# A change to a kernel

A Trainium2 kernel in raw Bass. Each change is traced through the code before it is run; then its result is given, and at the end why.

## The inputs

From the reference program:

~~~python
D_MODEL = 1024
BATCH = 1
SEQ = 256
DEPTH = 2
HEAD_DIM = 64
N_MOBA_HEADS = D_MODEL // (2 * HEAD_DIM)
N_DSA_HEADS = D_MODEL // (2 * HEAD_DIM)
MOBA_WIDTH = N_MOBA_HEADS * HEAD_DIM
DSA_WIDTH = N_DSA_HEADS * HEAD_DIM
MIX_WIDTH = MOBA_WIDTH + DSA_WIDTH
ROPE_THETA = 500000.0
ROPE_DIM = HEAD_DIM // 4
MOBA_BLOCK = 256
MOBA_TOPK = 3
MOBA_Q_CHUNK = 32
N_IDX_HEADS = 8
IDX_DIM = 64
DSA_TOPK = 256
DSA_Q_CHUNK = 64
D_FF = 2816
CONV_WIDTH = 3
NORM_EPS = 1e-6
N_MOD = 6
PROJ_WIDTH = 3 * MOBA_WIDTH + 3 * DSA_WIDTH + N_IDX_HEADS * IDX_DIM + IDX_DIM + N_IDX_HEADS
GRID_W = 64
CTX_LEN = 256
EPS = 1e-6
ROPE_BASE = 10000.0
MLA_HEADS = 8
MLA_Q_RANK = D_MODEL // 4
MLA_KV_RANK = D_MODEL // 8
MLA_NOPE = 64
MLA_ROPE = 32
MLA_V = 64
MLA_IN = MLA_Q_RANK + MLA_KV_RANK + MLA_ROPE
MLA_SCALE = (MLA_NOPE + MLA_ROPE) ** -0.5
Q_BLOCK = 128
CONV_DIM = D_MODEL // 2
EVEN_IN = MLA_IN + 3 * CONV_DIM
EVEN_MIX = MLA_HEADS * MLA_V + CONV_DIM
ML_HEADS = 4
ML_CHUNK = 64
def setup_inputs(seed=0):
    out = dict(first_inputs(seed))
    for name, value in second_inputs(seed + 1).items():
        if name != "x":
            out[name + "_2"] = value
    return out
def setup_inputs(seed=0):
    import zlib
    import numpy as np
    out = dict(_drawn_inputs(seed))
    spreads = {}
    factors = {'g_post_mix': 3.967,
     'g_pre_ffn': 3.388,
     'b_conv': 4.233,
     'g_post_ffn': 4.332,
     'norm1_g_2': 4.593,
     'norm2_g_2': 46.176,
     'mla_q_norm_2': 32.005,
     'mla_kv_norm_2': 32.403,
     'mla_w_uq_2': 2.746,
     'mlstm_head_g_2': 64.0,
     'norm_f_g_2': 8.534}
    for name, (base, spread) in spreads.items():
        noise = np.random.default_rng([zlib.crc32(name.encode()), seed]).standard_normal(out[name].shape)
        drawn = base * np.exp(spread * noise) if base else spread * noise
        out[name] = __import__('jax').numpy.asarray(drawn.astype(out[name].dtype))
    for name, factor in factors.items():
        out[name] = (out[name] * factor).astype(out[name].dtype)
    return out
~~~

## The kernel

This version passes the check below. Parts that the changes do not touch are left out, as marked.

~~~python
from contextlib import ExitStack
import concourse.bass as bass
from concourse import mybir
F32 = mybir.dt.float32
F32R = mybir.dt.float32r
U32 = mybir.dt.uint32
ALU = mybir.AluOpType
ACT = mybir.ActivationFunctionType
AX = mybir.AxisListType.X
NEG = -1.0e30
GONE = -3.0e38
EPS = 1e-6
NSLOT = 9
CONSTS = {}
_at = 0
for _n, _w in (("id", 128), ("cm", 512), ("cmb", 512), ("one", 128), ("up", 128), ("lo", 128),
               ("cs1", 16), ("sn1", 16), ("cs2", 32), ("sn2", 32), ("io", 16)):
    CONSTS[_n] = (_at, _w)
    _at += _w
NCONST = _at
SLAB = NCONST + 4096 + 27648 + 8192 + 6144 + 4096 + 512 + 32 + 512 + 188
class Engine:
    def __init__(self, eng, sem, chain):
        self.eng, self.sem, self.chain = eng, sem, chain
        self.n = 0
        self.seen = {}
        self.open = False
    def wait(self, *deps):
        for d in deps:
            if d is None:
                continue
            if isinstance(d, list):
                self.wait(*d)
                continue
            key, sem, val = d
            if val > self.seen.get(key, 0):
                self.eng.wait_ge(sem, val)
                self.seen[key] = val
    def last(self):
        assert not self.open
        return (self.sem.name, self.sem, self.n)
    def __call__(self, f, *deps, sig=True, chain=None):
        self.wait(*deps)
        if (self.chain if chain is None else chain) and self.n:
            self.wait(self.last())
        ins = f(self.eng)
        self.open = not sig
        if sig:
            ins.then_inc(self.sem, 1)
            self.n += 1
            return self.last()
class Joined:
    def __init__(self, *parts):
        self.parts = parts
    def __getitem__(self, k):
        return next(p[k] for p in self.parts if k in p)
def program(nc, D, out):
    with ExitStack() as ctx:
        def sb(name, cols, dt=F32):
            return ctx.enter_context(nc.sbuf_tensor(name, [128, cols], dt))
        def sem(name):
            return ctx.enter_context(nc.semaphore(name))
        ctx.enter_context(nc.sbuf_tensor("slab", [128, SLAB], F32))
        base = [nc.sbuf_base - 4 * SLAB]
        def at(name, cols, dt=F32, where=None):
            a = base[0] if where is None else where
            if where is None:
                base[0] += 4 * cols
            return nc.alloc_sbuf_tensor_at(name, [128, cols], dt, offset=a), a
        C, _ = at("C", NCONST)
        X, _ = at("X", 4096)
        AR, ar_at = at("AR", 27648)
        HTt, ht_at = at("HT", 8192)
        MODt, _ = at("MOD", 6144)
        T, _ = at("T", 4096)
        SM, _ = at("SM", 512)
        CC, _ = at("CC", 32)
        BR, _ = at("BR", 512)
        WC, _ = at("WC", 188)
        HLR, _ = at("HLR", 12288, F32R, ar_at + 4 * 4096)
        HTR, _ = at("HTR", 8192, F32R, ht_at)
        GTR, _ = at("GTR", 11264, F32R, ar_at + 4 * 16384)
        PSt = ctx.enter_context(nc.psum_tensor("PS", [128, 4096], F32))
        PE = Engine(nc.tensor, sem("s_pe"), False)
        V = Engine(nc.vector, sem("s_v"), True)
        A = Engine(nc.scalar, sem("s_a"), True)
        G = Engine(nc.gpsimd, sem("s_g"), False)
        S = Engine(nc.sync, sem("s_s"), False)
        def cst(n):
            a, w = CONSTS[n]
            return C[:, a:a + w]
        ident = cst("id")
        def view(buf, a, *dims):
            n = 1
            for d in dims:
                n *= d
            v = buf[:, a:a + n]
            if len(dims) == 2:
                return v.rearrange("p (a b) -> p a b", b=dims[1])
            if len(dims) == 3:
                return v.rearrange("p (a b c) -> p a b c", b=dims[1], c=dims[2])
            return v
        Xt = view(X, 0, 4, 1024)
        HH_, HL_ = view(HTR, 0, 8, 512), view(HTR, 4096, 8, 512)
        MOD = view(MODt, 0, 6, 1024)
        BIG = 16384
        dsems = {}
        def dma(eng, name, dst, src, *deps):
            if name not in dsems:
                dsems[name] = [sem("d_" + name), 0]
            s = dsems[name]
            eng.wait(*deps)
            if s[1]:
                eng.wait(("d_" + name, s[0], s[1]))
            eng.eng.dma_start(dst, src).then_inc(s[0], 16)
            s[1] += 16
            return ("d_" + name, s[0], s[1])
        def fence(*engs):
            toks = [e.last() for e in (PE, V, A, G) if e.n]
            for e in engs:
                e.wait(*toks)
        bank_free = [[] for _ in range(8)]
        turn = [0]
        def bank():
            while bank_free[turn[0] % 8] is None:
                turn[0] += 1
            i = turn[0] % 8
            turn[0] += 1
            deps = bank_free[i]
            bank_free[i] = None
            return i, PSt[:, i * 512:(i + 1) * 512], deps
        def release(i, tok):
            bank_free[i] = [tok]
        RAWS = {0: AR[:, 0:2048], 1: AR[:, 2048:4096], 2: X[:, 2048:4096], 3: AR[:, 12288:14336],
                4: AR[:, 14336:16384]}
        raws = []
        ring_free = {}
        loads = [0]
        def load(src, nk, nw):
            i = raws[loads[0] % len(raws)]
            loads[0] += 1
            dst = view(RAWS[i], 0, nk, nw)
            deps = ring_free[i]
            assert deps is not None
            ring_free[i] = None
            tok = dma(S, f"w{i}", dst, src, deps)
            return i, dst, tok
        def unload(i, tok):
            ring_free[i] = [tok]
        hl_free = {}
        hls = []
        splits = [0]
        def set_rings(raw, hl, *deps):
            toks = [t for r in (ring_free, hl_free) for t in r.values()] + list(deps)
            raws[:], hls[:] = raw, hl
            loads[0] = splits[0] = 0
            ring_free.clear()
            hl_free.clear()
            for i in raw:
                ring_free[i] = toks
            for j in hl:
                hl_free[j] = toks
        def load_split(src, nk, nw):
            i, raw, tw = load(src, nk, nw)
            j = hls[splits[0] % len(hls)]
# ... lines 166 to 176 left out
        ready = []
        def ahead():
            while plan and len(ready) < len(hls) and hl_free[hls[splits[0] % len(hls)]] is not None:
                ready.append(load_split(*plan.pop(0)))
        def take_w(nk, nw):
            ahead()
            j, hi, lo, tw = ready.pop(0)
            assert tuple(hi.shape) == (128, nk, nw), (hi.shape, nk, nw)
            return j, hi, lo, tw
        def done_w(j, tok):
            hl_free[j] = [tok]
        def lin_reqs(w, nk, cols):
            wv = w.rearrange("(c p) n -> p c n", p=128)
            kk = min(nk, 4)
            return [(wv[:, k0:k0 + kk, c0:min(c0 + 512, cols[1])], kk, min(512, cols[1] - c0))
                    for c0 in range(cols[0], cols[1], 512) for k0 in range(0, nk, kk)]
        def up_reqs(l):
            ws = [D[n][l].rearrange("(c p) n -> p c n", p=128) for n in ("w_up_act", "w_up_lin")]
            return [(w[:, :, c0:c0 + 256], 8, 256) for c0 in range(0, 2816, 256) for w in ws]
        def down_reqs(l):
            wd = D["w_down"][l].rearrange("(c p) n -> p c n", p=128)
            return [(wd[:, c0:c0 + 2, :], 2, 1024) for c0 in range(0, 22, 2)]
        def conv_reqs():
            wv = D["even_w_in_2"][0].rearrange("(c p) n -> p c n", p=128)
            return [(wv[:, :, 416 + 512 * i + 128 * j:672 + 512 * i + 128 * j], 8, 256)
                    for j in (0, 2) for i in (1, 2, 0)]
        def key_reqs(l):
            wq = D["peer_w_q_2"][l].rearrange("(c p) n -> p c n", p=128)
            return [(wq[:, :, u * 128:u * 128 + 256], 8, 256) for u in range(0, 16, 2)]
        def mm3(bk, lh, ll, rh, rl, start, stop, sig):
            PE(lambda e: e.matmul(bk, lh, rh, start=start, stop=False), sig=False)
            PE(lambda e: e.matmul(bk, lh, rl, start=False, stop=False), sig=False)
            return PE(lambda e: e.matmul(bk, ll, rh, start=False, stop=stop), sig=sig)
        bg = []
        def fill(n=1):
            for _ in range(n):
                if bg:
                    bg.pop(0)()
        smn = [0]
        def sm(n):
            if smn[0] + n > 512:
                smn[0] = 0
            a = smn[0]
            smn[0] += n
            return SM[:, a:a + n]
        ev = [0]
        def evac(dst, src, *deps):
            ev[0] += 1
            if ev[0] % 2:
                return A(lambda e: e.activation(dst, src, ACT.Copy), *deps)
            return V(lambda e: e.tensor_copy(dst, src), *deps)
# ... lines 228 to 239 left out
        def mods(w, row0, jobs, A0):
# ... lines 241 to 243 left out
            used = []
            def first_half(j, outs, hh, kh):
                if hh == 0 and kh == 0:
                    for ci, dst, kind, gain in outs:
# ... lines 248 to 267 left out
                if kh == 1:
                    pieces[0] += 1
                    hold.append(used[:])
                    used.clear()
            def second_half(keep=0):
                if len(hold) <= keep:
                    return
# ... lines 275 to 302 left out
            return steps, last
        dum = CC[:, 24:25]
        V(lambda e: e.memset(dum, 1.0))
        A.wait(V.last())
        mod_free = [None] * 6
        def rstd(srcs, width, junk, *deps):
            n = len(srcs)
            ss, ms, sq, rs = sm(n), sm(n), sm(n), sm(n)
            A(lambda e: e.activation(dum, dum, ACT.Sqrt))
            A.wait(*deps)
            for i, s in enumerate(srcs):
                A(lambda e: e.activation(junk(i), s, ACT.Square, accum_out=ss[:, i:i + 1]), chain=(i == 0))
            V(lambda e: e.tensor_scalar(ms, ss, 1.0 / width, EPS, ALU.mult, ALU.add), A.last())
            A(lambda e: e.activation(sq, ms, ACT.Sqrt), V.last())
            V(lambda e: e.reciprocal(rs, sq), A.last())
            return rs
        def modnorm(H, tiles, modrow, mt):
            rs = rstd([Xt[:, t, :] for t in tiles], 1024, lambda i: H[:, tiles[i], :], V.last())
            toks = {}
            for i, t in enumerate(tiles):
                sh, sc = modrow(t)
                V(lambda e: e.scalar_tensor_tensor(out=H[:, t, :], in0=Xt[:, t, :], scalar=rs[:, i:i + 1],
                                                   in1=MOD[:, sc, :], op0=ALU.mult, op1=ALU.mult),
                  A.last(), mt[sc])
                toks[t] = (V if i % 2 else G)(
                    lambda e: e.tensor_tensor(H[:, t, :], H[:, t, :], MOD[:, sh, :], ALU.add), mt[sh], V.last())
            for i, t in enumerate(tiles):
                sh, sc = modrow(t)
                mod_free[sh] = mod_free[sc] = [toks[x] for x in tiles]
            return toks
        def turn4(dst, src, nchunk, *deps):
            toks = []
            for c0 in range(0, nchunk, 4):
                n = min(4, nchunk - c0)
                bi, bk, bd = bank()
                PE.wait(bd, *deps)
                for i in range(n):
                    tp = PE(lambda e: e.transpose(bk[:, i * 128:(i + 1) * 128],
                                                  src[:, (c0 + i) * 128:(c0 + i + 1) * 128], ident),
                            sig=(i == n - 1))
                tv = evac(dst(c0, n), bk[:, 0:n * 128].rearrange("p (a b) -> p a b", b=128), tp)
                release(bi, tv)
                toks.append(tv)
            return toks
        def turn4s(c_at, t, src, nchunk, *deps):
            toks = []
            for c0 in range(0, nchunk, 4):
                n = min(4, nchunk - c0)
                bi, bk, bd = bank()
                PE.wait(bd, *deps)
                for i in range(n):
                    tp = PE(lambda e: e.transpose(bk[:, i * 128:(i + 1) * 128],
                                                  src[:, (c0 + i) * 128:(c0 + i + 1) * 128], ident),
                            sig=(i == n - 1))
                b3 = bk[:, 0:n * 128].rearrange("p (a b) -> p a b", b=128)
                hi = HH_[:, c_at + c0:c_at + c0 + n, t * 128:(t + 1) * 128]
                lo = HL_[:, c_at + c0:c_at + c0 + n, t * 128:(t + 1) * 128]
                th = A(lambda e: e.activation(hi, b3, ACT.Copy), tp)
                tl = V(lambda e: e.tensor_tensor(lo, b3, hi.bitcast(F32), ALU.subtract), th)
                release(bi, tl)
                toks.append(tl)
            return toks
        def halves(kc, t):
            return HH_[:, kc, t * 128:(t + 1) * 128], HL_[:, kc, t * 128:(t + 1) * 128]
        def linear(w, nk, cols, tiles, lhs, take, *deps):
            wv = w.rearrange("(c p) n -> p c n", p=128)
            kk = min(nk, 4)
            PE.wait(*deps)
            for c0 in range(cols[0], cols[1], 512):
                n = min(512, cols[1] - c0)
                bs = [bank() for _ in tiles]
                outs = []
                for k0 in range(0, nk, kk):
                    j, hi, lo, tw = take_w(kk, n)
                    ahead()
                    PE.wait(tw)
                    for (bi, bk, bd), t in zip(bs, tiles):
                        PE.wait(bd)
                        for kc in range(kk):
                            lh, ll = lhs(k0 + kc, t)
                            tp = mm3(bk[:, 0:n], lh, ll, hi[:, kc, :], lo[:, kc, :], k0 + kc == 0,
                                     k0 + kc == nk - 1, kc == kk - 1)
                        if k0 + kk == nk:
                            outs.append((t, bi, bk, tp))
                    done_w(j, tp)
                    ahead()
                    if k0 + kk < nk:
                        fill()
                for t, bi, bk, tp in outs:
                    release(bi, take(t, c0, n, bk[:, 0:n], tp))
                fill()
        def pipeline(n, *stages):
            keep = {}
            for i in range(n + len(stages) - 1):
                for k, st in enumerate(stages):
                    if 0 <= i - k < n:
                        keep[i - k] = st(i - k) if k == 0 else st(i - k, keep[i - k])
        ACB = [AR[:, BIG + 10240 + 512 * i:BIG + 10752 + 512 * i] for i in range(2)]
        def mix_jobs(l):
            return [(1, [(0, 1, "scale", D["g_pre_mix"][l])]), (0, [(0, 0, "shift", None)]),
                    (2, [(0, 2, "gate", D["g_post_mix"][l])])]
        def start_bg(sm_):
            assert not bg
            bg.extend(sm_[0])
            return sm_[1]
        def flush():
            fill(len(bg))
        def first(l, mt):
# ... lines 411 to 414 left out
            H = view(T, 0, 2, 1024)
            th = modnorm(H, [0, 1], lambda t: (0, 1), mt)
            toks = []
            for t in range(2):
                toks += turn4s(0, t, H[:, t, :], 8, th[t])
            PR = view(AR, BIG, 2, 3656)
            linear(D["w_in"][l], 8, (0, 3656), [0, 1], halves,
                   lambda t, c0, n, bk, tp: evac(PR[:, t, c0:c0 + n], bk, tp), toks)
            flush()
            fence(PE, V, A)
            RT = view(T, 2048, 4, 256)
# ... lines 426 to 436 left out
            QT = view(HTt, 0, 4, 256)
            KT = view(HTt, 1024, 4, 256)
            QT2 = view(HTt, 2048, 4, 256)
            KT2 = view(HTt, 3072, 4, 256)
            QI = view(AR, BIG + 7312, 4, 256)
            KI = view(AR, BIG + 8336, 1, 256)
            KK = view(AR, BIG + 8592, 2, 128)
            SCO = view(AR, BIG + 8848, 2, 256)
            MSK = view(AR, BIG + 9360, 2, 256)
# ... lines 446 to 458 left out
            R = view(T, 2048, 8, 256)
# ... lines 460 to 463 left out
            for t in range(2):
# ... lines 465 to 491 left out
                V(lambda e: e.tensor_tensor(sc, sc, cst("cm")[:, t * 256:t * 256 + kw], ALU.add))
                def top64(t=t, sc=sc, kw=kw):
                    for r in range(8):
                        m8 = sm(8)
                        V(lambda e: e.max(m8, sc))
                        V(lambda e: e.match_replace(sc, m8, sc, GONE))
                        yield
                    mk = MSK[:, t, 0:kw]
                    V(lambda e: e.tensor_scalar(mk, sc, -1.0e38, NEG, ALU.is_gt, ALU.mult))
                    V(lambda e: e.tensor_tensor(mk, mk, cst("cm")[:, t * 256:t * 256 + kw], ALU.add))
                idx_steps.append(top64())
            SB = [view(HTt, 4096 + i * 1024, 4, 256) for i in range(2)]
            PT = [view(HTt, 6144 + i * 1024, 8, 128) for i in range(2)]
            O = view(T, 0, 2, 1024)
# ... lines 506 to 545 left out
            def s2(u, kept):
# ... lines 547 to 551 left out
                for kt in range(t + 1):
                    bi, bk, bd = bank()
                    PE.wait(bd, ta)
                    for i in range(4):
                        tp = PE(lambda e: e.transpose(bk[:, i * 128:(i + 1) * 128],
# ... lines 557 to 589 left out
            for t in range(2):
                for k in range(2):
                    o = O[:, t, k * 512:k * 512 + 512]
                    gg = T[:, 2048 + k * 512:2560 + k * 512]
                    V(lambda e: e.scalar_tensor_tensor(out=o, in0=o, scalar=rs[:, 2 * t + k:2 * t + k + 1], in1=gg,
                                                       op0=ALU.mult, op1=ALU.mult), tg)
                toks += turn4s(0, t, O[:, t, :], 8, V.last())
            Y = view(T, 0, 2, 1024)
            fence(A, V)
            linear(D["w_out"][l], 8, (0, 1024), [0, 1], halves,
                   lambda t, c0, n, bk, tp: evac(Y[:, t, c0:c0 + n], bk, tp), toks)
            def add_y(gate, mt):
                jk = view(T, 2048, 2, 1024)
                rs = rstd([Y[:, t, :] for t in range(2)], 1024, lambda i: jk[:, i, :], V.last(), PE.last())
                for t in range(2):
                    V(lambda e: e.scalar_tensor_tensor(out=Y[:, t, :], in0=Y[:, t, :], scalar=rs[:, t:t + 1],
                                                       in1=MOD[:, gate, :], op0=ALU.mult, op1=ALU.mult), mt[gate])
                    V(lambda e: e.tensor_tensor(Xt[:, t, :], Xt[:, t, :], Y[:, t, :], ALU.add))
                mod_free[gate] = V.last()
            add_y(2, mt2 if l == 0 else mt)
            fence(PE, V, A)
            th = modnorm(H, [0, 1], lambda t: (3, 4), mt2)
            AF = [T[:, 512 * i:512 * i + 512] for i in range(2)]
# ... lines 613 to 618 left out
            WC_ = view(WC, 88 * l, 4, 22)
            toks = []
            for t in range(2):
                toks += turn4s(0, t, H[:, t, :], 8, th[t])
            GTH, GTL = view(GTR, 0, 22, 256), view(GTR, 5632, 22, 256)
            UP = view(T, 2048, 4, 256)
            CV = view(T, 3072, 4, 256)
# ... lines 626 to 628 left out
            cvf = [None] * 4
            PE.wait(toks)
            for c0 in range(0, 2816, 256):
                b4 = []
                for _ in range(2):
                    j, wh, wlo, tw = take_w(8, 256)
                    PE.wait(tw)
                    if _:
# ... lines 637 to 668 left out
                fill()
            flush()
            fence(PE, A, V)
            bs = [bank() for _ in range(4)]
            PE.wait([b[2] for b in bs])
            for c0 in range(0, 22, 2):
                j, wh, wlo, tw = take_w(2, 1024)
                PE.wait(tw)
                for c in range(2):
                    for t in range(2):
                        ts = slice(t * 128, (t + 1) * 128)
                        for hh in range(2):
                            hs = slice(hh * 512, (hh + 1) * 512)
                            tp = mm3(bs[2 * t + hh][1], GTH[:, c0 + c, ts], GTL[:, c0 + c, ts], wh[:, c, hs],
                                     wlo[:, c, hs], c0 + c == 0, c0 + c == 21, c == 1 and t == 1 and hh == 1)
                done_w(j, tp)
                ahead()
            for t in range(2):
                for hh in range(2):
                    b = bs[2 * t + hh]
                    release(b[0], evac(Y[:, t, hh * 512:(hh + 1) * 512], b[1], tp))
            add_y(5, mt2)
            fence(PE, V, A, G)
            return mt_next
        def softmax_unit(bk, tp, n, scale, P, free):
            mx, nm, su = sm(1), sm(1), sm(1)
            V(lambda e: e.tensor_reduce(mx, bk[:, 0:n], AX, ALU.max), tp)
            V(lambda e: e.tensor_scalar(nm, mx, -scale, None, ALU.mult))
            ta = A(lambda e: e.activation(P[:, 0:n], bk[:, 0:n], ACT.Exp, bias=nm, scale=scale, accum_out=su),
                   V.last(), free)
            return su, ta
        def even(mt):
            t_ctx = dma(G, "ctx", Xt[:, 2:4, :], D["ctx_2"].rearrange("(t p) d -> p t d", p=128), ring_free[2])
            set_rings([0, 1, 3, 4], [0, 1], ring_free[2])
            plan.extend(lin_reqs(D["even_w_in_2"][0], 8, (0, 416)) + conv_reqs()
                        + lin_reqs(D["mla_w_uq_2"][0], 2, (0, 768)) + lin_reqs(D["mla_w_ukv_2"][0], 1, (0, 1024))
                        + lin_reqs(D["even_w_out_2"][0], 8, (0, 1024)) + key_reqs(0))
            ahead()
            A.wait(t_ctx)
            V.wait(t_ctx)
            H = view(T, 0, 4, 1024)
            th = modnorm(H, [0, 1, 2, 3], lambda t: (0, 1) if t < 2 else (3, 4), mt)
            toks = []
            for t in range(4):
                toks += turn4s(0, t, H[:, t, :], 8, th[t])
# ... lines 714 to 718 left out
            PQ = view(AR, BIG, 4, 416)
            Q = view(AR, BIG + 1664, 4, 768)
            K = view(AR, BIG + 4736, 4, 768)
            VV = view(AR, BIG + 7808, 4, 512)
            W = D["even_w_in_2"][0]
            linear(W, 8, (0, 416), [0, 1, 2, 3], halves,
                   lambda t, c0, n, bk, tp: evac(PQ[:, t, c0:c0 + n], bk, tp), toks)
            fence(V, A)
            CT = view(T, 0, 4, 512)
            Z = [view(T, 2048, 2, 260)[:, i, :] for i in range(2)]
            CW = view(WC, 176, 3, 4)
            UB = T[:, 3072:3584]
# ... lines 731 to 783 left out
            def take_kv(t, c0, n, bk, tp):
                s = bk.rearrange("p (h d) -> p h d", d=128)
                h0 = c0 // 128
                A(lambda e: e.activation(Kh[:, t, h0:h0 + 4, 0:64], s[:, :, 0:64], ACT.Copy), tp)
                return A(lambda e: e.activation(VV[:, t, h0 * 64:h0 * 64 + 256].rearrange("p (h d) -> p h d", d=64),
                                                s[:, :, 64:128], ACT.Copy))
# ... lines 790 to 793 left out
            RT = view(T, 2048, 4, 128)
# ... lines 795 to 811 left out
            P = [HTt[:, 2048 + 512 * i:2560 + 512 * i] for i in range(2)]
            PT = [HTt[:, 3072 + 512 * i:3584 + 512 * i] for i in range(2)]
            O = view(T, 2048, 4, 512)
# ... lines 815 to 841 left out
            def s2(u, kept):
# ... lines 843 to 846 left out
                bi, bk, bd = bank()
                PE.wait(bd, ta)
                for i in range(n):
                    tp = PE(lambda e: e.transpose(bk[:, i * 128:(i + 1) * 128], P[u % 2][:, i * 128:(i + 1) * 128],
# ... lines 851 to 882 left out
        def residual(w, tiles, lhs, gate, mt, *deps):
            def take(t, c0, n, bk, tp):
                tmp = T[:, (take.i % 4) * 512:(take.i % 4) * 512 + 512]
                take.i += 1
                tv = V(lambda e: e.tensor_tensor(tmp, bk, MOD[:, gate(t), c0:c0 + n], ALU.mult), tp, mt[gate(t)])
                V(lambda e: e.tensor_tensor(Xt[:, t, c0:c0 + n], Xt[:, t, c0:c0 + n], tmp, ALU.add))
                return tv
            take.i = 0
            linear(w, 8, (0, 1024), tiles, lhs, take, *deps)
            for t in tiles:
                mod_free[gate(t)] = V.last()
        def peer(l, tiles, mt, modrow, gate, nxt=None):
            nt = len(tiles)
            fence(PE, V, A)
            H = view(T, 0, 4, 1024)
            th = modnorm(H, tiles, modrow, mt)
            toks = []
            for t in tiles:
                toks += turn4s(0, t, H[:, t, :], 8, th[t])
            mtn = start_bg(nxt()) if nxt else mt
            SC = view(AR, BIG + 2048, 4, 2048)
            E0 = AR[:, BIG + 10240:BIG + 11264]
            wq = D["peer_w_q_2"][l].rearrange("(c p) n -> p c n", p=128)
            sk = [None] * 4
            QB = [view(AR, BIG, 2, 512)[:, i, :] for i in range(2)]
            SKB = [view(AR, BIG + 1024, 2, 512)[:, i, :] for i in range(2)]
# ... lines 909 to 945 left out
            GW = [HTt[:, 5120 + 128 * i:5248 + 128 * i] for i in range(2)]
            IDXU = [HTt[:, 5376 + 128 * i:5504 + 128 * i].bitcast(U32) for i in range(2)]
            DT = [HTt[:, 5632 + 128 * i:5760 + 128 * i] for i in range(2)]
            DG = [HTt[:, 5888 + 128 * i:6016 + 128 * i] for i in range(8)]
            dg_free = [None] * 8
            TMP = [HTt[:, 512 * i:512 * i + 512] for i in range(2)]
# ... lines 952 to 954 left out
            def idx_at(u, a, n):
                i, h = units[u]
                return IDXU[i % 2][:, 16 * h + a:16 * h + a + n] if u else E0[:, 208 + a:208 + a + n].bitcast(U32)
            def gw_at(u, a, n):
                i, h = units[u]
                return GW[i % 2][:, 16 * h + a:16 * h + a + n] if u else E0[:, 224 + a:224 + a + n]
            def top16(vals, idx, src):
                return [lambda: V(lambda e: e.max(vals[:, 0:8], src)),
                        lambda: V(lambda e: e.max_index(idx[:, 0:8], vals[:, 0:8], src)),
                        lambda: V(lambda e: e.match_replace(src, vals[:, 0:8], src, GONE)),
                        lambda: V(lambda e: e.max(vals[:, 8:16], src)),
                        lambda: V(lambda e: e.max_index(idx[:, 8:16], vals[:, 8:16], src))]
            def topk(u):
                i, h = units[u]
                W = HTt[:, 4096:5120] if u else E0
                VL = view(W, 0, 2, 16)
                IXU = W[:, 32:64].bitcast(U32).rearrange("p (a b) -> p a b", b=16)
                IXF = view(W, 64, 2, 16)
                TV = W[:, 96:112]
                PXU = W[:, 112:128].bitcast(U32)
                ABU = W[:, 128:160].bitcast(U32)
                ABF = W[:, 160:192]
                EX = W[:, 192:208]
                CD = W[:, 256:512]
                OH = W[:, 512:1024]
# ... lines 980 to 992 left out
                def ex():
                    A(lambda e: e.activation(EX, EX, ACT.Exp, accum_out=su), V.last())
                    V(lambda e: e.tensor_scalar(ABU[:, 0:16], PXU, 4, None, ALU.logical_shift_right))
# ... lines 996 to 1004 left out
                def fin():
                    idx_tok[u] = V(lambda e: e.scalar_tensor_tensor(out=idx_at(u, 0, 16), in0=ABF[:, 0:16],
                                                                    scalar=128.0, in1=ABF[:, 16:32],
                                                                    op0=ALU.mult, op1=ALU.add))
# ... lines 1009 to 1013 left out
            def s3(u, te):
                if u == 1:
                    V.wait(te)
                if u >= 10:
                    assert not bg
                    if u == 10:
                        V.wait(acc_free)
                    for _ in range(7):
                        if ahead_0:
                            ahead_0.pop(0)()
                return te
# ... lines 1025 to 1032 left out
            GR = 2
            prev = None
            todo = []
            for g in range(len(units) * (16 // GR) + 1):
# ... lines 1037 to 1068 left out
                if prev is not None:
# ... lines 1070 to 1084 left out
                    if s0 + GR == 128:
                        t = tiles[i]
                        for hh in range(2):
# ... lines 1088 to 1090 left out
                            release(acc[hh][0], tv)
                            V(lambda e: e.tensor_tensor(Xt[:, t, cs], Xt[:, t, cs], TMP[hh], ALU.add))
                        mod_free[gate(t)] = V.last()
                prev = cur
            fence(PE, V, A, G, S)
            return mtn
        def odd(mt):
            set_rings([0, 1, 3, 4], [0, 1], PE.last(), V.last())
            W = D["odd_w_in_2"][0]
# ... lines 1100 to 1103 left out
            H = view(T, 0, 4, 1024)
            th = modnorm(H, [0, 1, 2, 3], lambda t: (0, 1) if t < 2 else (3, 4), mt)
            toks = []
            for t in range(4):
                toks += turn4s(0, t, H[:, t, :], 8, th[t])
            W = D["odd_w_in_2"][0]
# ... lines 1110 to 1117 left out
            Op = view(AR, BIG + 7232, 2, 1024)
            lhs = halves
            linear(W, 8, (0, 512), [0, 1], lhs, lambda t, c0, n, bk, tp: evac(Qp[:, t, :], bk, tp), toks)
            linear(W, 8, (512, 1024), [0, 1, 2, 3], lhs, lambda t, c0, n, bk, tp: evac(Kp[:, t, :], bk, tp))
            linear(W, 8, (1024, 2048), [0, 1, 2, 3], lhs,
                   lambda t, c0, n, bk, tp: evac(Vp[:, t, c0 - 1024:c0 - 1024 + n], bk, tp))
            linear(W, 8, (2048, 2064), [0, 1, 2, 3], lhs, lambda t, c0, n, bk, tp: evac(Gp[:, t, :], bk, tp))
# ... lines 1125 to 1132 left out
            L = view(T, 0, 4, 16)
            E_ = view(T, 64, 4, 16)
# ... lines 1135 to 1152 left out
            B = view(T, 128, 4, 8)
            U = view(T, 160, 4, 8)
# ... lines 1155 to 1159 left out
            UT = T[0:8, 512:1024]
# ... lines 1161 to 1168 left out
            EB = [HTt[:, 1536 + 512 * i:2048 + 512 * i] for i in range(6)]
            PT = [HTt[:, 4608 + 512 * i:5120 + 512 * i] for i in range(2)]
            HH = view(T, 2048, 2, 1024)
# ... lines 1172 to 1237 left out
            def s2(u, tv):
                h, t = units[u]
                E0 = EB[(u % 3) * 2]
                bi, bk, bd = bank()
                PE.wait(bd, tv)
                for i in range(4):
                    tp = PE(lambda e: e.transpose(bk[:, i * 128:(i + 1) * 128], E0[:, i * 128:(i + 1) * 128], ident),
                            sig=(i == 3))
                e_free[u % 3] = tp
                te = evac(PT[u % 2], bk, tp, pt_free[u % 2])
                release(bi, te)
                return te
            def s3(u, te):
                h, t = units[u]
                bi, bk, bd = bank()
                PE.wait(bd, te)
                for i in range(4):
                    tp = PE(lambda e: e.matmul(bk[:, 0:256], PT[u % 2][:, i * 128:(i + 1) * 128],
                                               Vp[:, i, h * 256:(h + 1) * 256], start=(i == 0), stop=(i == 3)),
                            sig=(i == 3))
                pt_free[u % 2] = tp
                release(bi, evac(HH[:, t, h * 256:(h + 1) * 256], bk[:, 0:256], tp))
# ... lines 1260 to 1279 left out
        mt = start_bg(mods(D["w_ada"][0], 0, mix_jobs(0)[:2], ACB))
        fill(2)
        t_x = dma(S, "x", Xt[:, 0:2, :], D["x"].rearrange("(t p) d -> p t d", p=128))
        for e in (V, A):
            e.wait(t_c, t_x)
        flush()
        CR = T[0:22, 0:1408].rearrange("p (j f) -> p j f", f=128)
# ... lines 1287 to 1293 left out
        bi, bk, bd = bank()
# ... lines 1295 to 1304 left out
        mt = first(0, mt)
        mt = first(1, mt)
        mt = even(mt)
        def peer0_mods():
            g1 = D["norm1_g_2"][1]
            two = mods(D["w_mod_2"][0], 24, [(5, [(1, 2, "gate", None), (2, 5, "gate", None)])], ACB)
            more = mods(D["w_mod_2"][1], 36, [(1, [(1, 1, "scale", g1), (2, 4, "scale", g1)]),
                                              (0, [(1, 0, "shift", None), (2, 3, "shift", None)])], ACB)
            return two[0] + more[0], Joined(two[1], more[1])
        mt = peer(0, [0, 1, 2, 3], mt, lambda t: (0, 1) if t < 2 else (3, 4), lambda t: 2 if t < 2 else 5,
                  peer0_mods)
        mt = odd(mt)
        peer(1, [0, 1], mt, lambda t: (0, 1), lambda t: 5)
        tg = dma(G, "g0", MOD[:, 0, :], D["norm_f_g_2"].partition_broadcast(128), mod_free[0])
        rs = rstd([Xt[:, t, :] for t in range(2)], 1024, lambda i: T[:, i * 1024:(i + 1) * 1024], V.last())
# ... lines 1320 to 1326 left out
def constants():
# ... lines 1328 to 1331 left out
    def put(n, a):
        s, w = CONSTS[n]
        out[:, s:s + w] = np.asarray(a, f).reshape(128, w)
# ... lines 1335 to 1349 left out
    col = np.tile(np.arange(64, dtype=f), 4)
# ... lines 1351 to 1353 left out
    put("io", np.tile(np.arange(16), (128, 1)))
    return out
_INS = ["x", "c", "w_ada", "b_ada", "g_pre_mix", "w_in", "g_moba_out", "g_dsa_out", "w_out", "g_post_mix",
# ... lines 1357 to 1360 left out
def kernel(**inputs):
# ... lines 1362 to 1376 left out
    feed, D = {}, {}
    for n, a in arrays.items():
        a = np.ascontiguousarray(a)
        feed["in_" + n] = a
        D[n] = nc.dram_tensor("in_" + n, a.shape, mybir.dt.from_np(a.dtype), kind="ExternalInput").ap()
    D["uv"] = [D.pop("uv0"), D.pop("uv1")]
    out = nc.dram_tensor("out_0", (1, 256, 1024), F32, kind="ExternalOutput").ap()
# ... lines 1384 to 1387 left out
~~~

## The check

Each version is built for the chip and then run in the instruction-level simulator with its race detector on. The run must end, and the outputs must be finite and agree with the reference within bounds. A version can fail by a data race, a semaphore race, a deadlock, NaN or inf, wrong values, a read of memory that it has not written, or a refusal by the build. The simulator fills memory that was never written with NaN and refuses most reads of bytes that still belong to an earlier tile. The race detector takes semaphore waits and drains, with what follows from them, as order. Queue order serves between TensorE's matmuls and transposes, except in the row-tile case below; on another engine it does not order a compute instruction's write after an earlier compute instruction's read, whatever the distance. It also counts as data races, when nothing orders them, two engines on one PSUM bank and 32-partition quadrant, reads included; two matmuls from different row tiles of one tiling mode into one bank and quadrant; and two Pool instructions in which different Q7 cores both read or both write the same 16 partitions, the cores being counted from each operand's start partition. A wait on an engine's compute instruction covers its earlier compute instructions. Most reads of SBUF or PSUM bytes last written under another tensor's name are refused, padding included.

## Change 1, to the kernel above

~~~diff
--- before.py
+++ after.py
@@ -302,34 +302,49 @@
             steps.append(second_half)
             return steps, last
         dum = CC[:, 24:25]
+        eps = CC[:, 25:26]
         V(lambda e: e.memset(dum, 1.0))
+        V(lambda e: e.memset(eps, EPS))
         A.wait(V.last())
         mod_free = [None] * 6
         def rstd(srcs, width, junk, *deps):
             n = len(srcs)
-            ss, ms, sq, rs = sm(n), sm(n), sm(n), sm(n)
+            ss, sq, rs = sm(n), sm(n), sm(n)
             A(lambda e: e.activation(dum, dum, ACT.Sqrt))
             A.wait(*deps)
             for i, s in enumerate(srcs):
                 A(lambda e: e.activation(junk(i), s, ACT.Square, accum_out=ss[:, i:i + 1]), chain=(i == 0))
-            V(lambda e: e.tensor_scalar(ms, ss, 1.0 / width, EPS, ALU.mult, ALU.add), A.last())
-            A(lambda e: e.activation(sq, ms, ACT.Sqrt), V.last())
+            A(lambda e: e.activation(sq, ss, ACT.Sqrt, scale=1.0 / width, bias=eps))
             V(lambda e: e.reciprocal(rs, sq), A.last())
             return rs
+        xt = {}
         def modnorm(H, tiles, modrow, mt):
-            rs = rstd([Xt[:, t, :] for t in tiles], 1024, lambda i: H[:, tiles[i], :], V.last())
-            toks = {}
-            for i, t in enumerate(tiles):
+            A(lambda e: e.activation(dum, dum, ACT.Sqrt))
+            tq, th, done = {}, {}, {}
+            for t in tiles:
+                ss, sq = sm(1), sm(1)
+                A(lambda e: e.activation(H[:, t, :], Xt[:, t, :], ACT.Square, accum_out=ss), xt[t])
+                tq[t] = (sq, A(lambda e: e.activation(sq, ss, ACT.Sqrt, scale=1.0 / 1024, bias=eps)))
+            def mod(t):
                 sh, sc = modrow(t)
-                V(lambda e: e.scalar_tensor_tensor(out=H[:, t, :], in0=Xt[:, t, :], scalar=rs[:, i:i + 1],
-                                                   in1=MOD[:, sc, :], op0=ALU.mult, op1=ALU.mult),
-                  A.last(), mt[sc])
-                toks[t] = (V if i % 2 else G)(
+                sq, ta = tq[t]
+                rs = sm(1)
+                V(lambda e: e.reciprocal(rs, sq), ta, xt[t])
+                V(lambda e: e.scalar_tensor_tensor(out=H[:, t, :], in0=Xt[:, t, :], scalar=rs,
+                                                   in1=MOD[:, sc, :], op0=ALU.mult, op1=ALU.mult), mt[sc])
+                th[t] = (V if t == tiles[0] else G)(
                     lambda e: e.tensor_tensor(H[:, t, :], H[:, t, :], MOD[:, sh, :], ALU.add), mt[sh], V.last())
-            for i, t in enumerate(tiles):
-                sh, sc = modrow(t)
-                mod_free[sh] = mod_free[sc] = [toks[x] for x in tiles]
-            return toks
+                for r in (sh, sc):
+                    mod_free[r] = [th[x] for x in th]
+            def prep(t):
+                k = tiles.index(t)
+                for x in tiles[k:k + 2]:
+                    if x not in th:
+                        mod(x)
+                if t not in done:
+                    done[t] = turn4s(0, t, H[:, t, :], 8, th[t])
+                return done[t]
+            return prep
         def turn4(dst, src, nchunk, *deps):
             toks = []
             for c0 in range(0, nchunk, 4):
@@ -364,10 +379,14 @@
             return toks
         def halves(kc, t):
             return HH_[:, kc, t * 128:(t + 1) * 128], HL_[:, kc, t * 128:(t + 1) * 128]
-        def linear(w, nk, cols, tiles, lhs, take, *deps):
+        def linear(w, nk, cols, tiles, lhs, take, *deps, prep=None, keep=None):
             wv = w.rearrange("(c p) n -> p c n", p=128)
             kk = min(nk, 4)
             PE.wait(*deps)
+            ptok = {}
+            if prep:
+                ahead()
+                ptok[tiles[0]] = prep(tiles[0])
             for c0 in range(cols[0], cols[1], 512):
                 n = min(512, cols[1] - c0)
                 bs = [bank() for _ in tiles]
@@ -377,7 +396,10 @@
                     ahead()
                     PE.wait(tw)
                     for (bi, bk, bd), t in zip(bs, tiles):
-                        PE.wait(bd)
+                        nx = tiles[tiles.index(t) + 1:][:1]
+                        if prep and nx and nx[0] not in ptok:
+                            ptok[nx[0]] = prep(nx[0])
+                        PE.wait(bd, ptok.get(t))
                         for kc in range(kk):
                             lh, ll = lhs(k0 + kc, t)
                             tp = mm3(bk[:, 0:n], lh, ll, hi[:, kc, :], lo[:, kc, :], k0 + kc == 0,
@@ -389,7 +411,10 @@
                     if k0 + kk < nk:
                         fill()
                 for t, bi, bk, tp in outs:
-                    release(bi, take(t, c0, n, bk[:, 0:n], tp))
+                    if keep:
+                        keep(t, c0 // 512, bi, bk, tp)
+                    else:
+                        release(bi, take(t, c0, n, bk[:, 0:n], tp))
                 fill()
         def pipeline(n, *stages):
             keep = {}
@@ -413,13 +438,10 @@
                                 [(4, [(0, 4, "scale", D["g_pre_ffn"][l])]), (3, [(0, 3, "shift", None)]),
                                  (5, [(0, 5, "gate", D["g_post_ffn"][l])])], ACB))
             H = view(T, 0, 2, 1024)
-            th = modnorm(H, [0, 1], lambda t: (0, 1), mt)
-            toks = []
-            for t in range(2):
-                toks += turn4s(0, t, H[:, t, :], 8, th[t])
+            prep = modnorm(H, [0, 1], lambda t: (0, 1), mt)
             PR = view(AR, BIG, 2, 3656)
             linear(D["w_in"][l], 8, (0, 3656), [0, 1], halves,
-                   lambda t, c0, n, bk, tp: evac(PR[:, t, c0:c0 + n], bk, tp), toks)
+                   lambda t, c0, n, bk, tp: evac(PR[:, t, c0:c0 + n], bk, tp), prep=prep)
             flush()
             fence(PE, V, A)
             RT = view(T, 2048, 4, 256)
@@ -594,21 +616,40 @@
                     V(lambda e: e.scalar_tensor_tensor(out=o, in0=o, scalar=rs[:, 2 * t + k:2 * t + k + 1], in1=gg,
                                                        op0=ALU.mult, op1=ALU.mult), tg)
                 toks += turn4s(0, t, O[:, t, :], 8, V.last())
-            Y = view(T, 0, 2, 1024)
             fence(A, V)
-            linear(D["w_out"][l], 8, (0, 1024), [0, 1], halves,
-                   lambda t, c0, n, bk, tp: evac(Y[:, t, c0:c0 + n], bk, tp), toks)
+            yb, ysq = {}, {}
+            def take_y(t, hh, bi, bk, tp):
+                if t not in ysq:
+                    ysq[t] = (sm(1), sm(1), sm(1), sm(1))
+                jk = T[:, 2048 + 512 * (2 * t + hh):2560 + 512 * (2 * t + hh)]
+                A(lambda e: e.activation(jk, bk, ACT.Square, accum_out=ysq[t][hh]), tp)
+                yb[t, hh] = (bi, bk)
             def add_y(gate, mt):
-                jk = view(T, 2048, 2, 1024)
-                rs = rstd([Y[:, t, :] for t in range(2)], 1024, lambda i: jk[:, i, :], V.last(), PE.last())
+                A(lambda e: e.activation(dum, dum, ACT.Sqrt))
+                tq = {}
                 for t in range(2):
-                    V(lambda e: e.scalar_tensor_tensor(out=Y[:, t, :], in0=Y[:, t, :], scalar=rs[:, t:t + 1],
-                                                       in1=MOD[:, gate, :], op0=ALU.mult, op1=ALU.mult), mt[gate])
-                    V(lambda e: e.tensor_tensor(Xt[:, t, :], Xt[:, t, :], Y[:, t, :], ALU.add))
+                    s0, s1_, b, sq = ysq.pop(t)
+                    A(lambda e: e.activation(b, s0, ACT.Identity, scale=1.0 / 1024, bias=eps))
+                    tq[t] = (sq, A(lambda e: e.activation(sq, s1_, ACT.Sqrt, scale=1.0 / 1024, bias=b)))
+                for t in range(2):
+                    sq, ta = tq[t]
+                    rs = sm(1)
+                    V(lambda e: e.reciprocal(rs, sq), ta)
+                    tx = []
+                    for hh in range(2):
+                        bi, bk = yb.pop((t, hh))
+                        cs = slice(512 * hh, 512 * hh + 512)
+                        y = T[:, 1024 * t + 512 * hh:1024 * t + 512 * hh + 512]
+                        tv = V(lambda e: e.scalar_tensor_tensor(out=y, in0=bk, scalar=rs, in1=MOD[:, gate, cs],
+                                                                op0=ALU.mult, op1=ALU.mult), mt[gate])
+                        release(bi, tv)
+                        tx.append((V if hh else G)(
+                            lambda e: e.tensor_tensor(Xt[:, t, cs], Xt[:, t, cs], y, ALU.add), tv))
+                    xt[t] = tx
                 mod_free[gate] = V.last()
+            linear(D["w_out"][l], 8, (0, 1024), [0, 1], halves, None, toks, keep=take_y)
             add_y(2, mt2 if l == 0 else mt)
-            fence(PE, V, A)
-            th = modnorm(H, [0, 1], lambda t: (3, 4), mt2)
+            prep = modnorm(H, [0, 1], lambda t: (3, 4), mt2)
             AF = [T[:, 512 * i:512 * i + 512] for i in range(2)]
             if l == 0:
                 nxt = mods(D["w_ada"][1], 12, mix_jobs(1), AF)
@@ -617,15 +658,14 @@
                            [(1, [(1, 1, "scale", D["norm1_g_2"][0]), (2, 4, "scale", D["norm1_g_2"][0])]),
                             (0, [(1, 0, "shift", None), (2, 3, "shift", None)])], AF)
             WC_ = view(WC, 88 * l, 4, 22)
-            toks = []
-            for t in range(2):
-                toks += turn4s(0, t, H[:, t, :], 8, th[t])
+            toks = [prep(t) for t in range(2)]
             GTH, GTL = view(GTR, 0, 22, 256), view(GTR, 5632, 22, 256)
             UP = view(T, 2048, 4, 256)
             CV = view(T, 3072, 4, 256)
             fence(V, A)
             mt_next = start_bg(nxt)
             upf = [None] * 4
+            gt = []
             cvf = [None] * 4
             PE.wait(toks)
             for c0 in range(0, 2816, 256):
@@ -633,7 +673,7 @@
                 for _ in range(2):
                     j, wh, wlo, tw = take_w(8, 256)
                     PE.wait(tw)
-                    if _:
+                    if _ and len(bg) > (2816 - c0) // 256:
                         fill()
                     for f in range(2):
                         b_ = bank()
@@ -666,29 +706,28 @@
                     th_ = A(lambda e: e.activation(GTH[:, ft, :], cv, ACT.Copy), tg_)
                     cvf[ft % 4] = G(lambda e: e.tensor_tensor(GTL[:, ft, :], cv, GTH[:, ft, :].bitcast(F32),
                                                               ALU.subtract), th_)
+                    gt.append(cvf[ft % 4])
                 fill()
             flush()
-            fence(PE, A, V)
             bs = [bank() for _ in range(4)]
             PE.wait([b[2] for b in bs])
             for c0 in range(0, 22, 2):
                 j, wh, wlo, tw = take_w(2, 1024)
                 PE.wait(tw)
-                for c in range(2):
-                    for t in range(2):
-                        ts = slice(t * 128, (t + 1) * 128)
+                PE.wait(gt[c0], gt[c0 + 1])
+                for t in range(2):
+                    ts = slice(t * 128, (t + 1) * 128)
+                    for c in range(2):
                         for hh in range(2):
                             hs = slice(hh * 512, (hh + 1) * 512)
                             tp = mm3(bs[2 * t + hh][1], GTH[:, c0 + c, ts], GTL[:, c0 + c, ts], wh[:, c, hs],
-                                     wlo[:, c, hs], c0 + c == 0, c0 + c == 21, c == 1 and t == 1 and hh == 1)
+                                     wlo[:, c, hs], c0 + c == 0, c0 + c == 21, c == 1 and hh == 1)
+                    if c0 == 20:
+                        for hh in range(2):
+                            take_y(t, hh, *bs[2 * t + hh][:2], tp)
                 done_w(j, tp)
                 ahead()
-            for t in range(2):
-                for hh in range(2):
-                    b = bs[2 * t + hh]
-                    release(b[0], evac(Y[:, t, hh * 512:(hh + 1) * 512], b[1], tp))
             add_y(5, mt2)
-            fence(PE, V, A, G)
             return mt_next
         def softmax_unit(bk, tp, n, scale, P, free):
             mx, nm, su = sm(1), sm(1), sm(1)
@@ -698,19 +737,14 @@
                    V.last(), free)
             return su, ta
         def even(mt):
-            t_ctx = dma(G, "ctx", Xt[:, 2:4, :], D["ctx_2"].rearrange("(t p) d -> p t d", p=128), ring_free[2])
+            xt[2] = xt[3] = dma(S, "ctx", Xt[:, 2:4, :], D["ctx_2"].rearrange("(t p) d -> p t d", p=128), ring_free[2])
             set_rings([0, 1, 3, 4], [0, 1], ring_free[2])
             plan.extend(lin_reqs(D["even_w_in_2"][0], 8, (0, 416)) + conv_reqs()
                         + lin_reqs(D["mla_w_uq_2"][0], 2, (0, 768)) + lin_reqs(D["mla_w_ukv_2"][0], 1, (0, 1024))
                         + lin_reqs(D["even_w_out_2"][0], 8, (0, 1024)) + key_reqs(0))
             ahead()
-            A.wait(t_ctx)
-            V.wait(t_ctx)
             H = view(T, 0, 4, 1024)
-            th = modnorm(H, [0, 1, 2, 3], lambda t: (0, 1) if t < 2 else (3, 4), mt)
-            toks = []
-            for t in range(4):
-                toks += turn4s(0, t, H[:, t, :], 8, th[t])
+            prep = modnorm(H, [0, 1, 2, 3], lambda t: (0, 1) if t < 2 else (3, 4), mt)
             g2 = D["norm2_g_2"]
             mtn = start_bg(mods(D["w_mod_2"][0], 24,
                                 [(2, [(1, 2, "gate", None), (2, 5, "gate", None)]),
@@ -722,7 +756,7 @@
             VV = view(AR, BIG + 7808, 4, 512)
             W = D["even_w_in_2"][0]
             linear(W, 8, (0, 416), [0, 1, 2, 3], halves,
-                   lambda t, c0, n, bk, tp: evac(PQ[:, t, c0:c0 + n], bk, tp), toks)
+                   lambda t, c0, n, bk, tp: evac(PQ[:, t, c0:c0 + n], bk, tp), prep=prep)
             fence(V, A)
             CT = view(T, 0, 4, 512)
             Z = [view(T, 2048, 2, 260)[:, i, :] for i in range(2)]
@@ -885,7 +919,7 @@
                 tmp = T[:, (take.i % 4) * 512:(take.i % 4) * 512 + 512]
                 take.i += 1
                 tv = V(lambda e: e.tensor_tensor(tmp, bk, MOD[:, gate(t), c0:c0 + n], ALU.mult), tp, mt[gate(t)])
-                V(lambda e: e.tensor_tensor(Xt[:, t, c0:c0 + n], Xt[:, t, c0:c0 + n], tmp, ALU.add))
+                xt[t] = V(lambda e: e.tensor_tensor(Xt[:, t, c0:c0 + n], Xt[:, t, c0:c0 + n], tmp, ALU.add))
                 return tv
             take.i = 0
             linear(w, 8, (0, 1024), tiles, lhs, take, *deps)
@@ -895,10 +929,8 @@
             nt = len(tiles)
             fence(PE, V, A)
             H = view(T, 0, 4, 1024)
-            th = modnorm(H, tiles, modrow, mt)
-            toks = []
-            for t in tiles:
-                toks += turn4s(0, t, H[:, t, :], 8, th[t])
+            prep = modnorm(H, tiles, modrow, mt)
+            toks = [prep(t) for t in tiles]
             mtn = start_bg(nxt()) if nxt else mt
             SC = view(AR, BIG + 2048, 4, 2048)
             E0 = AR[:, BIG + 10240:BIG + 11264]
@@ -1090,7 +1122,7 @@
                                    tp, mtn[gate(t)])
                             release(acc[hh][0], tv)
                             V(lambda e: e.tensor_tensor(Xt[:, t, cs], Xt[:, t, cs], TMP[hh], ALU.add))
-                        mod_free[gate(t)] = V.last()
+                        xt[t] = mod_free[gate(t)] = V.last()
                 prev = cur
             fence(PE, V, A, G, S)
             return mtn
@@ -1102,10 +1134,7 @@
             plan.extend(lin_reqs(D["odd_w_out_2"][0], 8, (0, 1024)) + key_reqs(1))
             ahead()
             H = view(T, 0, 4, 1024)
-            th = modnorm(H, [0, 1, 2, 3], lambda t: (0, 1) if t < 2 else (3, 4), mt)
-            toks = []
-            for t in range(4):
-                toks += turn4s(0, t, H[:, t, :], 8, th[t])
+            prep = modnorm(H, [0, 1, 2, 3], lambda t: (0, 1) if t < 2 else (3, 4), mt)
             W = D["odd_w_in_2"][0]
             g2 = D["norm2_g_2"]
             mtn = start_bg(mods(D["w_mod_2"][1], 36,
@@ -1117,8 +1146,9 @@
             Gp = view(AR, BIG + 7168, 4, 16)
             Op = view(AR, BIG + 7232, 2, 1024)
             lhs = halves
-            linear(W, 8, (0, 512), [0, 1], lhs, lambda t, c0, n, bk, tp: evac(Qp[:, t, :], bk, tp), toks)
-            linear(W, 8, (512, 1024), [0, 1, 2, 3], lhs, lambda t, c0, n, bk, tp: evac(Kp[:, t, :], bk, tp))
+            linear(W, 8, (0, 512), [0, 1], lhs, lambda t, c0, n, bk, tp: evac(Qp[:, t, :], bk, tp), prep=prep)
+            linear(W, 8, (512, 1024), [0, 1, 2, 3], lhs, lambda t, c0, n, bk, tp: evac(Kp[:, t, :], bk, tp),
+                   prep=prep)
             linear(W, 8, (1024, 2048), [0, 1, 2, 3], lhs,
                    lambda t, c0, n, bk, tp: evac(Vp[:, t, c0 - 1024:c0 - 1024 + n], bk, tp))
             linear(W, 8, (2048, 2064), [0, 1, 2, 3], lhs, lambda t, c0, n, bk, tp: evac(Gp[:, t, :], bk, tp))
@@ -1280,6 +1310,7 @@
         mt = start_bg(mods(D["w_ada"][0], 0, mix_jobs(0)[:2], ACB))
         fill(2)
         t_x = dma(S, "x", Xt[:, 0:2, :], D["x"].rearrange("(t p) d -> p t d", p=128))
+        xt[0] = xt[1] = t_x
         for e in (V, A):
             e.wait(t_c, t_x)
         flush()
~~~

### Trace

1. Hunks in order.
- `eps = CC[:, 25:26]` and its memset are new. `rstd` drops `ms` and runs Sqrt on ScalarE with scale and a bias pointer.
- `modnorm` now squares and roots per tile, waits on `xt[t]`, and returns a lazy `prep(t)`. Buffers: T (as H), MOD, HH_/HL_, SM.
- `linear` gains `prep` and `keep`.
- `first`: lazy prep; `take_y` squares PSUM banks into T[2048:4096]; `add_y` reads PSUM and splits the Xt adds between G and V. The fence before modnorm goes.
- FFN: a `gt` list, a thinned fill, the fence before the down product removed, t outside c, and the last `fence(PE, V, A, G)` removed.
- `even`: the ctx DMA moves to S and its token goes into `xt[2]`, `xt[3]`. `residual`, `peer`, `odd` and the start record `xt` and use prep.

2. `eps`. Could A read it before the write? Both memsets come before `A.wait(V.last())`. CC has 32 columns, so 25 is in range. The printed lines use column 24 as `dum`; other CC uses are left out. The bias is a [128,1] fp32 SBUF operand, which the Trainium skill's ScalarE page allows alongside a scale.

3. `rstd`. The squares after i=0 are unchained, and the new Sqrt names no token. A has chain True, so the Sqrt waits for `A.last()`, which covers every square. V waits for `A.last()` before the reciprocal. The value is sqrt(ss/width + EPS), as before.

4. `modnorm` in `first(0)`, tiles 0 and 1. A squares Xt[0] into T[0:1024] after `xt[0]=t_x`, then Sqrt waits through the chain. `mod(0)`: V waits `ta`, takes the reciprocal, writes H[0], and V adds the shift. `mod(1)`: V writes H[1], and G adds after `V.last()`. G's in-place write is ordered after V's write, and `turn4s` makes PE wait on `th[t]`. The hi and lo writes end in `tl`, which followed `th`, so waiting on `tl` covers both halves.

5. Does lazy preparation let a background MOD write overtake a read? For the rows that modnorm reads, `mod_free` is set only when `mod` is emitted. In `even`, the k0=0 pass of the first linear calls prep for tile 0 before the loop, then tiles 1, 2, 3, all before the first `fill()`. In `odd`, the first linear has tiles [0,1]; prep(0) emits mod 0 and 1. With `tiles` of modnorm being four long, prep(1) slices [1,2] and emits mod 2. Two fills follow, one between the k halves and one at the end. The second linear then calls prep(2), emitting mod 3, before any fill of its own. The first job in the visible pattern in `even` writes gate rows 2 and 5; `odd`'s own job list is not printed. Tile 3 reads rows 3 and 4. With a job made of two `hh` and two `kh` halves, two steps do not reach a second job. Parts of `mods` are left out, so this rests on the visible shape of `first_half(j, outs, hh, kh)`.

6. Banks while prep runs inside linear. `bs` holds four in `even`, and prep takes one at a time and releases it. In `odd`'s second linear, background pieces may hold some; the number is in left-out `mods` lines. Only two steps have run, so one piece at most is open. For one with two outs this leaves room for a fifth bank. `bank()` would spin only with all eight held.

7. w_out with `keep`. At c0=0 two banks are taken and kept; at c0=512 two more. Four are held, and `bg` was flushed after w_in, so no other long holder appears. `ysq[t]` is made at hh=0 and reused at hh=1. A reads each bank after its `tp`. jk for (t,hh) is T[2048+512*(2t+hh)], four disjoint pieces that end at 4096. The earlier `gg` readers are covered by `fence(A, V)`.

8. `add_y`. A's order: four squares, dum, then Identity giving b0 = s0/1024+eps, Sqrt(s1/1024+b0), then tile 1. Each waits for A's last, so b is complete as a bias. V's `ta` for tile 0 covers all four squares, including the read of each bank. V reads the bank (one PSUM input, MOD in SBUF), writes y, and releases with `tv`. G adds hh=0, V adds hh=1, both SBUF only. No bank is read by A and V at once.
G reads Xt that a DMA wrote: V waited for `t_x`, and G waits `tv`. In `add_y(5)` G reads Xt columns that G wrote in `add_y(2)`, with chain False. V waited `xt[t]` in `mod`, and G later waits a newer V token, so that read is ordered too.

9. Fence before the FFN modnorm removed. A writes H[t]=T[1024t:...] over y of tile t. The y readers are G (hh=0) and V (hh=1), exactly `xt[t]=tx`, which A waits on. HH_ rewritten for tile t: the old readers are w_out matmuls, whose final `tp`s A waited on in `take_y`; V follows A. Closed by `tp` in `A(..., ACT.Square ..., tp)`.

10. Down product without its fence. `gt` gets one G token per ft, 22 in all. c0=0 waits gt[0], gt[1]; c0=10 waits gt[10], gt[11]; c0=20 waits gt[20], gt[21]. The G op waits `th_`, so GTH is covered as well. The signal is now `c == 1 and hh == 1`, one per t; start holds at chunk 0, stop at 21, for each bank. At c0=20, t=0, A squares banks 0 and 1 of bs while PE writes the banks of t=1, which are different.
Does jk overwrite UP or CV too soon? A waits `tp`, which follows PE's wait on every gt token, so the last reads of cv by G are done; A's own are chained. UP readers in the left-out lines feed cv before `tg_`.
y lands on AF (T[0:1024]) after `flush()`. `fence(V, A)` before `start_bg` suggests AF's writer is V, which chains into `add_y`; PE readers are before the last `tp`. A G reader cannot be excluded from left-out `mods` lines, and none is shown.

11. Fence at the end of `first` removed. GTL ends at AR 27648 and ACB is AR[26624:27648], so `first(1)`'s background work overwrites bytes that down matmuls read. The final `tp` for t=1 is waited by A's third and fourth squares; `ta` follows, V waits `ta`, G waits `tv`. All three engines are behind the last matmul. PR evacuations run on A and V, also behind it.

12. `even`. The ctx DMA on S waits `ring_free[2]`, writes X[:,2048:4096], and tiles 2 and 3 wait that token on A and again on V in `mod`. H tiles 2 and 3 overwrite jk, which A itself wrote, chained. `set_rings` carries the old hl tokens, so raws 3 and 4 over split slot 2 stay guarded.

13. `peer`, `residual` and the final norm. `xt[t]` is the latest V add each time. The final `rstd` waits `V.last()`, and every late Xt write is V's. `peer` keeps its fence. The types fit: `wait` flattens lists and unpacks tuples. In `first`, `toks = []` is gone near the top, while `toks += turn4s(...)` stands later; a reset may stand in left-out lines.

14. Weighing. No printed line leads to a failure. The riskiest new accesses are jk over UP/CV and the reuse of ACB/GTL without a fence, both closed by the `tp` that A waits on after PE's wait on `gt`. What remains open is in `mods` (banks held, users of AF) and the `toks` reset. The forecast is a pass.

Verdict before the run: it passes the check (chance of passing: 75 in 100).

### Result

The version failed with a data race.

~~~text
RaceCondition: Single-core race (core 0)
WRITE(T_54) without proper synchronization with prior op READ(T_54) which is PE instruction #9, but this WRITE is only synchronized with PE instructions through #6.
Prior Instruction I-229 :  PE Matmult wait:S[d_wc22]>=16 out=[dt.float32@PS_set+2048:[[4096, 128], [1, 22]]] in=[dt.float32@C_49_set:[[1648, 22], [1, 22]], dt.float32@T_54_set:[[4096, 22], [1, 128]]] start_tensor_calc=True stop_tensor_calc=True is_transpose=True tile_size=(32, 128) tile_position=(0, 0)  update:S[s_pe]++1
Current Instruction I-285 : ACT Activation wait:S[s_a]>=6 out=[dt.float32@T_54_set:[[4096, 128], [1, 1024]], dt.float32@SM_55_set+24:[[512, 128], [1, 1]]] in=[dt.float32@X_50_set:[[4096, 128], [1, 1024]], 0, 1, 0] func=ActivationFunctionType.Square  update:S[s_a]++1
~~~

## Trying a fix

The message pairs a transpose, PE instruction #9, which reads 22 rows and 128 columns at the start of `T_54`, with a Square that writes `T_54` columns 0 to 1023. ScalarE has waited for PE only through #6. The read goes through `CR = T[0:22, 0:1408]`; the write is tile 0's junk output `H[:, t, :]` in `modnorm`, called from `first(0, mt)`. The old call gave `rstd` the dependency `V.last()`, likely behind the transposes' evacuation. The new Square names only `xt[t]`, here `t_x`: that covers X, not T. Tile 1's Square also overlaps `CR`. A repair can put ScalarE behind the start-up users of T. Later calls have `xt` after `add_y`, or a fence, for this; so one fence before `first(0, mt)` serves and keeps the per-tile waits.

~~~diff
--- before.py
+++ after.py
@@ -1334,4 +1334,5 @@
                         + down_reqs(l))
         ahead()
+        fence(A)
         mt = first(0, mt)
         mt = first(1, mt)
~~~

`fence(A)` makes ScalarE wait for the latest PE, VectorE, ScalarE and Pool tokens, PE #9 included, before either Square writes T. VectorE follows through `ta`, and Pool through `V.last()`. The fence takes no bank or memory, and the waited work is already issued, so no deadlock should follow. The remaining risk is a race that this one hid, chiefly users of AF, UP or ACB in left-out lines after the removed fences. A pass is more likely than not. Chance of passing: 77 in 100.

The patched version passed the check.

The pass confirms the missing order at the first `modnorm`, and `fence(A)` cures it; the patched version was not run on a chip. Naming the V, A and G tokens too may order more than needed. "Later calls have `xt` after `add_y`, or a fence" is false for `even`'s tiles 2 and 3: their `xt` is the ctx load, and ScalarE's chain and earlier waits on `tp` order T. That V's token stood behind the evacuations was a guess at left-out lines.

## Why change 1 failed

The deciding rule, that semaphore waits and drains, with what follows from them, count as order, comes from the check. Before the change the wait of `rstd` on `V.last()` protected these bytes, very likely by carrying the PE order. The Trainium skill's overview calls unsynced concurrent access to the same memory a real hazard, so on a chip the transposes could read squares of x in place of the values in `CR`.

The trace in hindsight. Step 4 stopped short: "A squares Xt[0] into T[0:1024] after `xt[0]=t_x`". It checked the input that A reads and did not ask who still used the bytes that A writes. Step 1 noted that modnorm waits on `xt[t]`, but no step listed the `V.last()` removed from the call of `rstd` and what it carried.

The printed code showed the danger: `CR = T[0:22, 0:1408]` just ahead of `bi, bk, bd = bank()`, then `mt = first(0, mt)` with H at T column 0. No fence stands in the printed lines between them, and `t_x` is issued before CR is defined, so its token cannot cover a reader of CR. The transposes themselves stand in left-out lines; the 22 rows and 128 columns in the message match `CR`.

Step 9 made this check for the FFN modnorm, but it was not made for the first call. Step 14 is therefore false in "No printed line leads to a failure", and it wrongly put the remaining risk in jk, ACB and GTL, `mods` and the `toks` reset.

To carry over. When a broad wait such as `V.last()` is narrowed to the token of the operand being read, list every earlier user of the buffer being written at each call, the first call after setup included, and find the order that still covers each of them.
